# A change to a kernel

A Trainium2 kernel in Tile. Each change is traced through the code before it is run; then its result is given, and at the end why.

## The inputs

From the reference program:

~~~python
D_MODEL = 1024
BATCH = 1
SEQ = 256
DEPTH = 2
CHUNK = 64
Q_BLOCK = 128
ROPE_THETA = 500000.0
ROPE_FRACTION = 4
NORM_EPS = 1e-6
N_MIXERS = 2
DIFF_HEAD_DIM = 64
DIFF_HEADS = D_MODEL // (2 * DIFF_HEAD_DIM)
DIFF_V_DIM = 2 * DIFF_HEAD_DIM
DSA_HEAD_DIM = 64
DSA_HEADS = D_MODEL // DSA_HEAD_DIM
DSA_Q_RANK = D_MODEL // 4
IDX_HEADS = 8
IDX_DIM = 64
TOPK_MAX = 256
D_FF = 4 * D_MODEL
N_DIFF_LAYERS = (DEPTH + 1) // 2
N_DSA_LAYERS = DEPTH // 2
kernel_name = "hybrid_diffattn_dsa_chunk_causal"
_drawn_inputs = setup_inputs
def setup_inputs(seed: int = 0) -> dict:
    key = jax.random.key(seed)
    ks = iter(jax.random.split(key, 32))
    D = D_MODEL
    def nrm(shape, scale):
        return jax.random.normal(next(ks), shape, jnp.float32) * scale
    def gain(shape):
        return 1.0 + nrm(shape, 0.02)
    nA, nB = N_DIFF_LAYERS, N_DSA_LAYERS
    dsa_in = DSA_Q_RANK + 2 * DSA_HEADS * DSA_HEAD_DIM + IDX_DIM + IDX_HEADS
    x = nrm((BATCH, SEQ, D), 1.0)
    offset = jax.random.randint(next(ks), (BATCH, 1), 0, 4096, dtype=jnp.int32)
    positions = (offset + jnp.arange(SEQ, dtype=jnp.int32)[None, :]).astype(jnp.int32)
    return {
        "x": x,
        "positions": positions,
        "norm_mix": gain((DEPTH, D)),
        "norm_mlp": gain((DEPTH, D)),
        "mlp_w1": nrm((DEPTH, D, D_FF), D ** -0.5),
        "mlp_w2": nrm((DEPTH, D_FF, D), D_FF ** -0.5),
        "diff_w_in": nrm((nA, D, 6 * DIFF_HEADS * DIFF_HEAD_DIM), D ** -0.5),
        "diff_q_norm": gain((nA, DIFF_HEAD_DIM)),
        "diff_k_norm": gain((nA, DIFF_HEAD_DIM)),
        "diff_lam_q1": nrm((nA, DIFF_HEAD_DIM), 0.1),
        "diff_lam_k1": nrm((nA, DIFF_HEAD_DIM), 0.1),
        "diff_lam_q2": nrm((nA, DIFF_HEAD_DIM), 0.1),
        "diff_lam_k2": nrm((nA, DIFF_HEAD_DIM), 0.1),
        "diff_subln": gain((nA, DIFF_V_DIM)),
        "diff_w_out": nrm((nA, DIFF_HEADS * DIFF_V_DIM, D), (DIFF_HEADS * DIFF_V_DIM) ** -0.5),
        "dsa_w_in": nrm((nB, D, dsa_in), D ** -0.5),
        "dsa_cq_norm": gain((nB, DSA_Q_RANK)),
        "dsa_w_uq": nrm((nB, DSA_Q_RANK, DSA_HEADS * DSA_HEAD_DIM), DSA_Q_RANK ** -0.5),
        "dsa_w_uq_idx": nrm((nB, DSA_Q_RANK, IDX_HEADS * IDX_DIM), DSA_Q_RANK ** -0.5),
        "dsa_q_norm": gain((nB, DSA_HEAD_DIM)),
        "dsa_k_norm": gain((nB, DSA_HEAD_DIM)),
        "dsa_w_out": nrm((nB, DSA_HEADS * DSA_HEAD_DIM, D), (DSA_HEADS * DSA_HEAD_DIM) ** -0.5),
    }
def setup_inputs(seed=0):
    import zlib
    import numpy as np
    out = dict(_drawn_inputs(seed))
    spreads = {}
    factors = {'diff_q_norm': 2.858,
     'diff_k_norm': 3.072,
     'diff_lam_q1': 3.651,
     'diff_lam_k1': 7.949,
     'diff_subln': 2.973,
     'dsa_cq_norm': 4.811,
     'dsa_q_norm': 8.0,
     'dsa_k_norm': 8.0}
    for name, (base, spread) in spreads.items():
        noise = np.random.default_rng([zlib.crc32(name.encode()), seed]).standard_normal(out[name].shape)
        drawn = base * np.exp(spread * noise) if base else spread * noise
        out[name] = __import__('jax').numpy.asarray(drawn.astype(out[name].dtype))
    for name, factor in factors.items():
        out[name] = (out[name] * factor).astype(out[name].dtype)
    return out
~~~

## The kernel

This version passes the check below.

~~~python
import math
from contextlib import ExitStack
import numpy as np
import concourse.bass as bass
import concourse.tile as tile
from concourse import mybir
from concourse._compat import with_exitstack
F32 = mybir.dt.float32
F32R = mybir.dt.float32r
I32 = mybir.dt.int32
AF = mybir.ActivationFunctionType
OP = mybir.AluOpType
AX = mybir.AxisListType
D = 1024
S = 256
FF = 4096
EPS = 1e-6
BIG = 1.0e30
LAM_INIT = 0.8 - 0.6 * math.exp(-0.3 * 0)
RND = 12582912.0
C_NORM = 0
C_GT = 32
C_SUB = 36
C_CQ = 37
C_ROPE = 40
C_INV = 120
C_ID = 128
C_LAM = 256
C_END = 512
INV_FREQ = [1.0, 0.1939227432012558, 0.03760603070259094, 0.007292664609849453,
            0.0014142135623842478, 0.00027424818836152554, 5.3182957344688475e-05, 1.0313385246263351e-05]
PAUSE = {"idx scores 1": 1, "idx transposes 0": 1, "idx transposes 1": 36, "q1 transposes 0": 1,
         "out0": 1, "out1": 2, "out2": 24, "out3": 27}
@with_exitstack
def trunk(ctx: ExitStack, tc: tile.TileContext, x_in, pos_in, pack_in, wf, out):
    nc = tc.nc
    E = ctx.enter_context
    const = E(tc.tile_pool(name="const", bufs=1))
    wraw = E(tc.tile_pool(name="wraw", bufs=3))
    wsp = E(tc.tile_pool(name="wsp", bufs=4))
    act = E(tc.tile_pool(name="act", bufs=8))
    qkp = E(tc.tile_pool(name="qkp", bufs=8))
    sc = E(tc.tile_pool(name="sc", bufs=2))
    tiny = E(tc.tile_pool(name="tiny", bufs=4))
    psum = E(tc.tile_pool(name="psum", bufs=8, space=bass.MemoryType.PSUM))
    mm = nc.tensor.matmul
    def acc():
        return psum.tile([128, 512], F32, name="acc", bufs=4)
    def wk():
        return psum.tile([128, 512], F32, name="wk", bufs=4)
    x = [const.tile([128, D], F32, name=f"x{t}") for t in range(2)]
    pack = const.tile([128, C_END], F32, name="pack")
    posi = const.tile([128, 2], I32, name="posi")
    def load_x(t, n):
        nc.sync.dma_start(x[t][:, n * 512:(n + 1) * 512], x_in[t * 128:(t + 1) * 128, n * 512:(n + 1) * 512])
    nc.scalar.preload_act_table_set("trig_and_small")
    load_x(0, 0)
    nc.scalar.dma_start(pack[:, :C_LAM], pack_in[:, :C_LAM])
    nc.scalar.dma_start(posi, pos_in)
    ident = pack[:, C_ID:C_ID + 128]
    cmask = const.tile([128, 384], F32, name="cmask")
    vt = const.tile([128, 2, D], F32, name="vt")
    nc.vector.memset(vt[:, 0, :128], 0.0)
    nc.gpsimd.memset(cmask, 0.0)
    nc.gpsimd.memset(cmask[0:64, 64:128], BIG)
    nc.gpsimd.memset(cmask[0:64, 320:384], BIG)
    for _ in range(7):
        mm(wk()[:, :128], vt[:, 0, :128], vt[:, 0, :128], start=True, stop=True)
    def pause(stage):
        return PAUSE.get(stage, 0)
    side = []
    inside = [False]
    def advance(e, to_end=False):
        was, inside[0] = inside[0], True
        while e in side and (to_end or e[0] <= 0):
            try:
                e[0] = next(e[1])
            except StopIteration:
                side.remove(e)
        inside[0] = was
    def spawn(gen):
        e = [0, gen]
        side.append(e)
        advance(e)
        return e
    def need(*es):
        for e in es:
            advance(e, True)
    def tick():
        if not inside[0]:
            for e in list(side):
                e[0] -= 1
                advance(e)
    off = [0]
    def unit(cols=2048, dmas=1, pieces=1, between=None):
        raw = wraw.tile([128, 2048], F32, name="raw")
        hi = wsp.tile([128, 2048], F32R, name="whi")
        lo = wsp.tile([128, 2048], F32R, name="wlo")
        src = bass.AP(tensor=wf.tensor, offset=wf.offset + off[0], ap=[[cols, 128], [1, cols]])
        off[0] += 128 * cols
        step = cols // dmas
        for i in range(dmas):
            c = slice(i * step, (i + 1) * step)
            nc.sync.dma_start(raw[:, c], src[:, c])
            if between is not None and i == 0:
                between()
        step = cols // pieces
        for i in range(pieces):
            c = slice(i * step, (i + 1) * step)
            nc.scalar.activation(hi[:, c], raw[:, c], AF.Copy)
            nc.vector.tensor_tensor(lo[:, c], raw[:, c], hi[:, c].bitcast(F32), op=OP.subtract)
        return hi[:, :cols], lo[:, :cols]
    def mm3(ps, ah, al, wh, wl, first, last):
        mm(ps, ah, wh, start=first, stop=False)
        tick()
        mm(ps, ah, wl, start=False, stop=False)
        tick()
        mm(ps, al, wh, start=False, stop=last)
        tick()
    eps = const.tile([128, 1], F32, name="eps")
    nc.vector.memset(eps, EPS)
    tables = []
    def rsqrt(ss, parts, shape, scon=None):
        v = tiny.tile(shape, F32, name="rs_v")
        y = tiny.tile(shape, F32, name="rs_y")
        a = tiny.tile(shape, F32, name="rs_a")
        r = tiny.tile(shape, F32, name="rs_r", bufs=6)
        with tc.issue_after(tables[0]):
            for i, m in parts:
                nc.vector.tensor_scalar(v[i], ss[i], m, EPS, op0=OP.mult, op1=OP.add)
                nc.scalar.activation(y[i], ss[i], AF.Ln, bias=eps[:, 0:1], scale=m)
            nc.scalar.activation(y, y, AF.Exp, scale=-0.5)
        nc.vector.tensor_tensor(a, y, y, op=OP.mult)
        nc.vector.scalar_tensor_tensor(a, a, -0.5, v, op0=OP.mult, op1=OP.mult)
        if scon is not None:
            nc.vector.tensor_tensor(y, y, scon, op=OP.mult)
        nc.vector.scalar_tensor_tensor(r, a, 1.5, y, op0=OP.add, op1=OP.mult)
        return r
    def rsqrt_start(v, shape):
        y = tiny.tile(shape, F32, name="rs_y")
        a = tiny.tile(shape, F32, name="rs_a")
        nc.vector.tensor_scalar(y.bitcast(I32), v.bitcast(I32), -0.5, float(0x5f3759df),
                                op0=OP.mult, op1=OP.add)
        for _ in range(3):
            nc.vector.tensor_tensor(a, y, y, op=OP.mult)
            nc.vector.scalar_tensor_tensor(a, a, -0.5, v, op0=OP.mult, op1=OP.mult)
            nc.vector.scalar_tensor_tensor(y, a, 1.5, y, op0=OP.add, op1=OP.mult)
        return y
    def row_scale(need_s):
        ss = tiny.tile([128, 2], F32, name="rowss")
        for t in range(2):
            j = sc.tile([128, D], F32, name="qn")
            with tc.issue_after(behind[0]):
                nc.scalar.activation(j, x[t], AF.Square, accum_out=ss[:, t:t + 1])
        v = tiny.tile([128, 2], F32, name="rowv")
        nc.vector.tensor_scalar(v, ss, 1.0 / D, EPS, op0=OP.mult, op1=OP.add)
        s2 = tiny.tile([128, 2], F32, name="rows2")
        nc.vector.reciprocal(s2, v)
        s = None
        if need_s:
            s = const.tile([128, 2], F32, name=f"srow{need_s}")
            nc.vector.tensor_copy(s, rsqrt_start(v, [128, 2]))
        return s, s2
    def new_h():
        return [[act.tile([128, 4, 256], F32R, name="act") for _ in range(2)] for _ in range(2)]
    behind = []
    def make_h(h, gc, t, n, js=(0, 1)):
        hi, lo = h[n]
        for j in js:
            ps = wk()[:, :256]
            for i in range(2):
                c = n * 4 + j * 2 + i
                nc.tensor.transpose(ps[:, i * 128:(i + 1) * 128], x[t][:, c * 128:(c + 1) * 128], ident)
            ops = [((slice(None), j * 2 + i, slice(t * 128, t * 128 + 128)), ps[:, i * 128:(i + 1) * 128],
                    pack[:, gc + n * 4 + j * 2 + i:gc + n * 4 + j * 2 + i + 1]) for i in range(2)]
            for o, p, g in ops:
                behind[:] = [nc.scalar.activation(hi[o], p, AF.Copy, scale=g).ins]
            for o, p, g in ops:
                nc.vector.scalar_tensor_tensor(lo[o], p, g, hi[o].bitcast(F32), op0=OP.mult, op1=OP.subtract)
    def lhs(h, kt, t):
        hi, lo = h[kt // 4]
        c = slice(t * 128, t * 128 + 128)
        return hi[:, kt % 4, c], lo[:, kt % 4, c]
    def project(ps, h, parts, n):
        nk = sum(p[2] for p in parts)
        k0 = 0
        for wh, wl, cnt in parts:
            wh = wh.rearrange("p (k n) -> p k n", n=n)
            wl = wl.rearrange("p (k n) -> p k n", n=n)
            for t in range(2):
                for i in range(cnt):
                    k = k0 + i
                    ah, al = lhs(h, k, t)
                    mm3(ps[t], ah, al, wh[:, i], wl[:, i], k == 0, k == nk - 1)
            k0 += cnt
    def quad(us):
        return [(wh, wl, 4) for wh, wl in us]
    rc = const.tile([128, 2, 5, 16], F32, name="rc")
    rsn = const.tile([128, 2, 5, 16], F32, name="rsn")
    def rope_tables():
        ve = nc.gpsimd
        posf = const.tile([128, 2], F32, name="posf")
        ve.tensor_copy(posf, posi)
        shp = [128, 2, 8]
        ang = const.tile(shp, F32, name="ang")
        for t in range(2):
            ve.tensor_scalar(ang[:, t], pack[:, C_INV:C_INV + 8], posf[:, t:t + 1], None, op0=OP.mult)
        tp = const.tile(shp, F32, name="tp")
        n = const.tile(shp, F32, name="rn")
        nh = const.tile(shp, F32, name="rnh")
        def take(v, m, c):
            ve.tensor_scalar(tp, m, c, None, op0=OP.mult)
            ve.tensor_tensor(v, v, tp, op=OP.subtract)
        def whole(o, v, c):
            ve.tensor_scalar(o, v, c, RND, op0=OP.mult, op1=OP.add)
            ve.tensor_scalar(o, o, RND, None, op0=OP.subtract)
        two_pi = 2.0 * math.pi
        a2 = const.tile(shp, F32, name="a2")
        whole(a2, ang, 2.0 ** -24)
        take(ang, a2, 2.0 ** 24)
        c1 = math.floor(two_pi * 2 ** 9) / 2 ** 9
        c2 = math.floor((two_pi - c1) * 2 ** 21) / 2 ** 21
        whole(n, ang, 1.0 / two_pi)
        ve.tensor_scalar(nh, n, 1.0 / 2048, RND, op0=OP.mult, op1=OP.add)
        ve.tensor_scalar(nh, nh, RND, 2048.0, op0=OP.subtract, op1=OP.mult)
        nl = const.tile(shp, F32, name="rnl")
        ve.tensor_tensor(nl, n, nh, op=OP.subtract)
        for c in (c1, c2):
            take(ang, nh, c)
            take(ang, nl, c)
        take(ang, n, two_pi - c1 - c2)
        b1 = math.floor(two_pi * 2 ** 14) / 2 ** 14
        def wrap(v):
            whole(n, v, 1.0 / two_pi)
            take(v, n, b1)
            take(v, n, two_pi - b1)
        k24 = -0.8939688666801969
        kh = math.floor(k24 * 2 ** 12) / 2 ** 12
        b = const.tile(shp, F32, name="rb")
        ve.tensor_scalar(b, a2, kh, None, op0=OP.mult)
        wrap(b)
        ve.tensor_tensor(ang, ang, b, op=OP.add)
        take(ang, a2, kh - k24)
        wrap(ang)
        lim = 3.1415925
        ve.tensor_scalar(ang, ang, lim, -lim, op0=OP.min, op1=OP.max)
        sn = const.tile([128, 2, 16], F32, name="sn")
        cs = const.tile([128, 2, 16], F32, name="cs")
        hp = const.tile([128, 1], F32, name="hp")
        nc.gpsimd.memset(hp, math.pi / 2)
        nc.scalar.activation(sn[:, :, 0:8], ang, AF.Sin)
        nc.scalar.activation(b, ang, AF.Abs)
        last = nc.scalar.activation(cs[:, :, 0:8], b, AF.Sin, bias=hp[:, 0:1], scale=-1.0)
        with tc.issue_after(last.ins):
            tables.append(nc.scalar.preload_act_table_set("natural_log_exp_and_others").ins)
        ve.tensor_scalar(sn[:, :, 8:16], sn[:, :, 0:8], -1.0, None, op0=OP.mult)
        ve.tensor_copy(cs[:, :, 8:16], cs[:, :, 0:8])
        g = pack[:, C_ROPE:C_ROPE + 80].rearrange("p (a b) -> p a b", b=16)
        for t in range(2):
            ve.tensor_tensor(rc[:, t], g, cs[:, t][:, None, :].to_broadcast([128, 5, 16]), op=OP.mult)
            ve.tensor_tensor(rsn[:, t], g, sn[:, t][:, None, :].to_broadcast([128, 5, 16]), op=OP.mult)
    def rope(v, t, ty, ng, ns, eng):
        shape = [128, ng, ns, 16]
        xv = v.rearrange("p (g s) d -> p g s d", g=ng)
        t1 = sc.tile([128, 8, 16], F32, name="rp1")[:, :ng * ns].rearrange("p (g s) d -> p g s d", g=ng)
        t2 = sc.tile([128, 8, 16], F32, name="rp2")[:, :ng * ns].rearrange("p (g s) d -> p g s d", g=ng)
        if ng == 1:
            shape = [128, ns, 16]
            xv, t1, t2 = v, t1[:, 0], t2[:, 0]
            tabs = [r[:, t, ty][:, None, :].to_broadcast(shape) for r in (rc, rsn)]
            q = lambda a, lo, hi: a[:, :, lo:hi]
        else:
            tabs = [r[:, t, ty:ty + ng][:, :, None, :].to_broadcast(shape) for r in (rc, rsn)]
            q = lambda a, lo, hi: a[:, :, :, lo:hi]
        eng.tensor_tensor(t1, q(xv, 0, 16), tabs[0], op=OP.mult)
        eng.tensor_tensor(t2, q(xv, 0, 16), tabs[1], op=OP.mult)
        eng.tensor_tensor(q(xv, 0, 8), q(t1, 0, 8), q(t2, 8, 16), op=OP.add)
        eng.tensor_tensor(q(xv, 8, 16), q(t1, 8, 16), q(t2, 0, 8), op=OP.add)
    def qk_post(ps, m, scon, ty, ng, nq, gcols, nm):
        qn = sc.tile([128, 2, 512], F32, name="qn")
        ss = tiny.tile([128, 2, 8], F32, name="qkss")
        for t in range(2):
            nc.scalar.activation(qn[:, t], ps[t], AF.Copy)
            sq = sc.tile([128, 512], F32, name="sq")
            nc.scalar.activation(sq, qn[:, t], AF.Square)
            nc.vector.tensor_reduce(ss[:, t], sq.rearrange("p (h d) -> p h d", d=64), axis=AX.X, op=OP.add)
        every = slice(None)
        parts = [((every, t), m[:, t:t + 1]) for t in range(2)]
        rs = rsqrt(ss, parts, [128, 2, 8], scon)
        for t in range(2):
            o = qn[:, t].rearrange("p (h d) -> p h d", d=64)
            if nq < 8:
                nc.vector.tensor_tensor(o[:, nq:], o[:, nq:],
                                        rs[:, t, nq:][:, :, None].to_broadcast([128, 8 - nq, 64]), op=OP.mult)
            rope(o, t, ty, ng, 8 // ng, nc.vector)
        res = []
        for b in range(2):
            yield pause(f"{nm} transposes {b}")
            pt = wk()
            for i in range(2):
                for t in range(2):
                    c = b * 256 + i * 128
                    nc.tensor.transpose(pt[:, i * 256 + t * 128:i * 256 + t * 128 + 128],
                                        qn[:, t, c:c + 128], ident)
            o = qkp.tile([128, 2, 256], F32, name="qkT")
            nc.scalar.activation(o.rearrange("p a b -> p (a b)"), pt, AF.Copy,
                                 scale=pack[:, gcols[b]:gcols[b] + 1])
            res.append(o)
        return res + [rs]
    TS = (slice(0, 128), slice(128, 384))
    def dots(q, k):
        ps = [wk() for _ in range(2)]
        for t in range(2):
            for r in range(2):
                rows = slice(64 * r, 64 * r + 64)
                mm(ps[r][:, TS[t]], q[rows, t * 128:t * 128 + 128], k[rows, 0:128 * t + 128], start=True, stop=True)
        return ps
    def scores(qT, kT, i, mask):
        res = []
        for ps in dots(qT[:, i], kT[:, i]):
            s = sc.tile([128, 384], F32, name="s", bufs=6)
            mn = tiny.tile([128, 2], F32, name="mn", bufs=8)
            for t in range(2):
                nc.vector.tensor_tensor_reduce(s[:, TS[t]], ps[:, TS[t]], mask[:, TS[t]], 1.0, 3.0e38,
                                               op0=OP.add, op1=OP.min, accum_out=mn[:, t:t + 1])
            res.append((s, mn))
        return res
    def expo(s, mn, nsc, z):
        p = s
        nb = tiny.tile([128, 2], F32, name="nb", bufs=8)
        nc.vector.scalar_tensor_tensor(nb, mn, -1.0, nsc, op0=OP.mult, op1=OP.mult)
        for t in range(2):
            nc.scalar.activation(p[:, TS[t]], s[:, TS[t]], AF.Exp, bias=nb[:, t:t + 1], scale=nsc[:, t:t + 1],
                                 accum_out=z[t])
        return p
    def to_keys(p):
        pt = wk()
        for i in range(3):
            nc.tensor.transpose(pt[:, i * 128:(i + 1) * 128], p[:, i * 128:(i + 1) * 128], ident)
        o = sc.tile([128, 384], F32, name="aT", bufs=8)
        nc.scalar.activation(o, pt[:, :384], AF.Copy)
        return o
    def weighted(ps, c, w, aT, v, vc):
        mm(ps[:, c:c + w], aT[:, 0:128], v[:, 0, vc:vc + w], start=True, stop=True)
        mm(ps[:, c + w:c + 2 * w], aT[:, 128:256], v[:, 0, vc:vc + w], start=True, stop=False)
        mm(ps[:, c + w:c + 2 * w], aT[:, 256:384], v[:, 1, vc:vc + w], start=False, stop=True)
    def out_proj(o, us, h, gc, needs=((),) * 4):
        ps = [[acc() for _ in range(2)] for _ in range(2)]
        for u, (wh, wl) in enumerate(us):
            need(*needs[u])
            wh = wh.rearrange("p (k n) -> p k n", n=D)
            wl = wl.rearrange("p (k n) -> p k n", n=D)
            for n in range(2):
                for t in range(2):
                    c = slice(n * 512, n * 512 + 512)
                    for i in range(2):
                        k = u * 2 + i
                        ah, al = lhs(o, k, t)
                        mm3(ps[t][n], ah, al, wh[:, i, c], wl[:, i, c], k == 0, k == 7)
                    if u == 3:
                        for j in range(2):
                            c = slice(n * 512 + j * 256, n * 512 + j * 256 + 256)
                            nc.vector.tensor_tensor(x[t][:, c], ps[t][n][:, j * 256:j * 256 + 256], x[t][:, c],
                                                    op=OP.add)
                            make_h(h, gc, t, n, (j,))
    def mlp(h, after):
        NB = FF // 512
        us = {}
        y = None
        def up(b):
            u1 = [unit(pieces=4 if b < 2 else 2) for _ in range(2)]
            uh = act.tile([128, 4, 256], F32R, name="act")
            ul = act.tile([128, 4, 256], F32R, name="act")
            us[b] = (uh, ul)
            w = [tuple(a.rearrange("p (k n) -> p k n", n=256) for a in u) for u in u1]
            def group(ps, m, ks):
                wh, wl = w[m // 2]
                c = slice((m % 2) * 128, (m % 2) * 128 + 128)
                for k in ks:
                    hh, hl = h[k // 4][0][:, k % 4], h[k // 4][1][:, k % 4]
                    mm(ps, wh[:, k, c], hh, start=k == 0, stop=False)
                    mm(ps, wh[:, k, c], hl, start=False, stop=False)
                    mm(ps, wl[:, k, c], hh, start=False, stop=k == 7)
            def post(ps, m, cnt):
                r = sc.tile([128, 512], F32, name="sq")[:, :cnt * 256]
                q = sc.tile([128, 512], F32, name="on")[:, :cnt * 256]
                nc.scalar.activation(r, ps, AF.Relu)
                nc.vector.tensor_tensor(q, r, r, op=OP.mult)
                oh = uh[:, m:m + cnt].rearrange("p a b -> p (a b)")
                ol = ul[:, m:m + cnt].rearrange("p a b -> p (a b)")
                nc.scalar.activation(oh, r, AF.Square)
                nc.vector.tensor_tensor(ol, q, oh.bitcast(F32), op=OP.subtract)
            if b == 0:
                pss = [(acc() if m < 2 else wk())[:, :256] for m in range(4)]
                for kk in range(2):
                    for m in range(4):
                        group(pss[m], m, range(kk * 4, kk * 4 + 4))
                for m in range(4):
                    post(pss[m], m, 1)
            else:
                for mh in range(2):
                    ps = wk()
                    for m in range(2):
                        group(ps[:, m * 256:(m + 1) * 256], mh * 2 + m, range(8))
                    post(ps, mh * 2, 2)
        up(0)
        _, s2 = row_scale(0)
        for b in range(NB):
            if b + 1 < NB:
                up(b + 1)
            if y is None:
                y = [[acc() for _ in range(2)] for _ in range(2)]
            u2 = [tuple(a.rearrange("p (k n) -> p k n", n=D) for a in unit(pieces=2)) for _ in range(2)]
            uh, ul = us.pop(b)
            last = b + 1 == NB
            order = ([(t, u, n) for t in range(2) for n in range(2) for u in range(2)] if last else
                     [(t, u, n) for u in range(2) for t in range(2) for n in range(2)])
            for t, u, n in order:
                wh, wl = u2[u]
                for i in range(2):
                    k = u * 2 + i
                    c = slice(n * 512, n * 512 + 512)
                    tc_ = slice(t * 128, t * 128 + 128)
                    mm3(y[t][n], uh[:, k, tc_], ul[:, k, tc_], wh[:, i, c], wl[:, i, c],
                        b == 0 and k == 0, last and k == 3)
                if last and u == 1:
                    for j in range(2):
                        c = slice(n * 512 + j * 256, n * 512 + j * 256 + 256)
                        nc.vector.scalar_tensor_tensor(x[t][:, c], y[t][n][:, j * 256:j * 256 + 256],
                                                       s2[:, t:t + 1], x[t][:, c], op0=OP.mult, op1=OP.add)
                        after(t, n, j)
    h = new_h()
    make_h(h, C_NORM, 0, 0)
    ua = [unit(dmas=4, pieces=4, between=lambda: load_x(0, 1))]
    make_h(h, C_NORM, 0, 1)
    for n in range(2):
        load_x(1, n)
        make_h(h, C_NORM, 1, n)
    ua.append(unit(dmas=2, pieces=4))
    nc.sync.dma_start(pack[:, C_LAM:], pack_in[:, C_LAM:])
    srow, s2 = row_scale(1)
    rope_tables()
    s2c = const.tile([128, 2], F32, name="s2c0")
    nc.vector.tensor_scalar(s2c, s2, 1.0 / 64, None, op0=OP.mult)
    scon = const.tile([128, 2, 8], F32, name="scon0")
    nc.vector.tensor_scalar(scon[:, :, 0:4], srow[:, :, None].to_broadcast([128, 2, 4]), -0.125, None, op0=OP.mult)
    nc.vector.tensor_scalar(scon[:, :, 4:8], srow[:, :, None].to_broadcast([128, 2, 4]), -1.0, None, op0=OP.mult)
    lamd = tiny.tile([128, 2], F32, name="lamd")
    for i in range(2):
        j = sc.tile([128, 64], F32, name="lamj")
        a = C_LAM + 128 * i
        nc.vector.tensor_tensor_reduce(j, pack[:, a:a + 64], pack[:, a + 64:a + 128], 1.0, 0.0,
                                       op0=OP.mult, op1=OP.add, accum_out=lamd[:, i:i + 1])
    lame = tiny.tile([128, 2], F32, name="lame")
    with tc.issue_after(tables[0]):
        nc.scalar.activation(lame, lamd, AF.Exp)
    nlam = const.tile([128, 1], F32, name="nlam")
    nc.vector.tensor_tensor(nlam, lame[:, 1:2], lame[:, 0:1], op=OP.subtract)
    nc.vector.tensor_scalar(nlam, nlam, LAM_INIT, None, op0=OP.subtract)
    gsub = const.tile([128, 1], F32, name="gsub")
    nc.vector.tensor_scalar(gsub, pack[:, C_SUB:C_SUB + 1], 1.0 - LAM_INIT, None, op0=OP.mult)
    def v_part(half, h, srow):
        ps = [acc() for _ in range(2)]
        project(ps, h, quad(take()), 512)
        for t in range(2):
            nc.scalar.activation(vt[:, t, half * 512:half * 512 + 512], ps[t], AF.Copy, scale=srow[:, t:t + 1])
    o = new_h()
    def diff_probs(ps, res, nm):
        qT, kT, rs = yield from qk_post(ps, s2c, scon, 0, 2, 4, (C_GT, C_GT + 1), nm)
        zs = tiny.tile([128, 2, 2, 2], F32, name="zs")
        aTs = []
        sts = []
        for hh in range(2):
            yield pause(f"{nm} scores {hh}")
            sts.append(scores(qT, kT, hh, cmask))
        for hh in range(2):
            z, st = zs[:, hh], sts[hh]
            p = [expo(*st[c], rs[:, :, 2 * hh + c], [z[:, c, t:t + 1] for t in range(2)]) for c in range(2)]
            rz = tiny.tile([128, 2], F32, name="rz")
            nc.vector.reciprocal(rz, z[:, 1])
            w = tiny.tile([128, 2], F32, name="w")
            nc.vector.scalar_tensor_tensor(w, z[:, 0], nlam[:, 0:1], rz, op0=OP.mult, op1=OP.mult)
            a = p[0]
            for t in range(2):
                nc.vector.scalar_tensor_tensor(a[:, TS[t]], p[1][:, TS[t]], w[:, t:t + 1],
                                               p[0][:, TS[t]], op0=OP.mult, op1=OP.add)
            yield pause(f"{nm} keys {hh}")
            aTs.append(to_keys(a))
        res += [aTs, zs]
    def diff_out(j, aTs, zs):
        ops = wk()
        for hh in range(2):
            weighted(ops, hh * 256, 128, aTs[hh], vt, (2 * j + hh) * 128)
        sq = sc.tile([128, 512], F32, name="sq")
        nc.scalar.activation(sq, ops, AF.Square)
        ss = tiny.tile([128, 2, 2], F32, name="oss")
        nc.vector.tensor_reduce(ss.rearrange("p a b -> p (a b)"), sq.rearrange("p (h d) -> p h d", d=128),
                                axis=AX.X, op=OP.add)
        z1 = zs[:, :, 0, :]
        rz = tiny.tile([128, 2, 2], F32, name="orz")
        nc.vector.reciprocal(rz, z1)
        nc.vector.tensor_tensor(ss, ss, rz, op=OP.mult)
        nc.vector.tensor_tensor(ss, ss, rz, op=OP.mult)
        rs = rsqrt(ss, [((slice(None),) * 3, 1.0 / 128)], [128, 2, 2], rz)
        on = sc.tile([128, 512], F32, name="on")
        for i in range(4):
            c = slice(i * 128, (i + 1) * 128)
            nc.scalar.activation(on[:, c], ops[:, c], AF.Copy, scale=rs[:, i // 2, i % 2:i % 2 + 1])
        yield pause(f"out{j}")
        pt = wk()
        for i in range(4):
            c = slice(i * 128, (i + 1) * 128)
            nc.tensor.transpose(pt[:, c], on[:, c], ident)
        k = 2 * j
        oh = o[k // 4][0][:, k % 4:k % 4 + 2].rearrange("p a b -> p (a b)")
        ol = o[k // 4][1][:, k % 4:k % 4 + 2].rearrange("p a b -> p (a b)")
        nc.scalar.activation(oh, pt, AF.Copy, scale=gsub[:, 0:1])
        nc.vector.scalar_tensor_tensor(ol, pt, gsub[:, 0:1], oh.bitcast(F32), op0=OP.mult, op1=OP.subtract)
    ready = []
    def pair():
        return [unit(pieces=2) for _ in range(2)]
    def take():
        return ready.pop(0) if ready else pair()
    pr = [[] for _ in range(4)]
    probs, outs = [], []
    for j in range(4):
        ps = [acc() for _ in range(2)]
        project(ps, h, quad(take() if j else ua), 512)
        if j == 0:
            ready.append(pair())
        probs.append(spawn(diff_probs(ps, pr[j], f"a{j}")))
    for n in range(2):
        v_part(n, h, srow)
        for j in (2 * n, 2 * n + 1):
            need(probs[j])
            outs.append(spawn(diff_out(j, *pr[j])))
    h = new_h()
    out_proj(o, take() + take(), h, C_NORM + 8, [[e] for e in outs])
    h1 = new_h()
    mlp(h, lambda t, n, j: make_h(h1, C_NORM + 16, t, n, (j,)))
    h = h1
    cps = [acc() for _ in range(2)]
    uc = [unit(cols=1968, pieces=2), unit(cols=1680, pieces=2)]
    ready.append(pair())
    project([p[:, :328] for p in cps], h,
            [(*uc[0], 6), (uc[1][0][:, :656], uc[1][1][:, :656], 2)], 328)
    cqh = act.tile([128, 4, 256], F32R, name="act")
    cql = act.tile([128, 4, 256], F32R, name="act")
    cq = [(cqh, cql)]
    rc2 = const.tile([128, 2], F32, name="rc2")
    qcon = const.tile([128, 2, 8], F32, name="qcon")
    smask = const.tile([128, 384], F32, name="smask")
    srow, s2 = row_scale(2)
    s2c = const.tile([128, 2], F32, name="s2c1")
    scon = const.tile([128, 2, 8], F32, name="scon1")
    def compress():
        craw = sc.tile([128, 2, 328], F32, name="qn")
        pt = wk()
        for t in range(2):
            nc.scalar.activation(craw[:, t], cps[t][:, :328], AF.Copy)
            for k in range(2):
                nc.tensor.transpose(pt[:, k * 256 + t * 128:k * 256 + t * 128 + 128],
                                    craw[:, t, k * 128:(k + 1) * 128], ident)
        for k in range(2):
            g = pack[:, C_CQ + k:C_CQ + k + 1]
            p = pt[:, k * 256:(k + 1) * 256]
            nc.scalar.activation(cqh[:, k], p, AF.Copy, scale=g)
            nc.vector.scalar_tensor_tensor(cql[:, k], p, g, cqh[:, k].bitcast(F32), op0=OP.mult, op1=OP.subtract)
        return craw
    def index(craw):
        nc.vector.tensor_scalar(s2c, s2, 1.0 / 64, None, op0=OP.mult)
        nc.vector.tensor_scalar(scon, srow[:, :, None].to_broadcast([128, 2, 8]), -1.0, None, op0=OP.mult)
        ss = tiny.tile([128, 2, 2], F32, name="css")
        for t in range(2):
            j = sc.tile([128, 512], F32, name="sq")
            nc.scalar.activation(j[:, :256], craw[:, t, :256], AF.Square, accum_out=ss[:, t, 0:1])
            nc.scalar.activation(j[:, 256:320], craw[:, t, 256:320], AF.Square, accum_out=ss[:, t, 1:2])
        nc.vector.tensor_scalar(ss[:, :, 0], ss[:, :, 0], 0.25, None, op0=OP.mult)
        rs = rsqrt(ss, [((slice(None), t), s2c[:, t:t + 1]) for t in range(2)], [128, 2, 2],
                   srow[:, :, None].to_broadcast([128, 2, 2]))
        nc.vector.scalar_tensor_tensor(rc2, rs[:, :, 0], 1.0 / 64, rs[:, :, 0], op0=OP.mult, op1=OP.mult)
        nc.vector.tensor_scalar(qcon, rs[:, :, 0:1].to_broadcast([128, 2, 8]), -0.125, None, op0=OP.mult)
        widx = const.tile([128, 2, 8], F32, name="widx")
        kin = const.tile([128, 2, 2, 64], F32, name="kin")
        for t in range(2):
            nc.vector.tensor_scalar(widx[:, t], craw[:, t, 320:328], srow[:, t:t + 1], 8.0 ** -0.5 * 64.0 ** -0.5,
                                    op0=OP.mult, op1=OP.mult)
            nc.vector.tensor_scalar(kin[:, t, 0], craw[:, t, 256:320], rs[:, t, 1:2], None, op0=OP.mult)
            rope(kin[:, t, 0:1], t, 4, 1, 1, nc.vector)
            nc.vector.tensor_copy(kin[:, t, 1], kin[:, t, 0])
        yield pause("idx queries")
        ps = [wk() for _ in range(2)]
        project(ps, cq, [(uc[1][0][:, 656:], uc[1][1][:, 656:], 2)], 512)
        yield pause("idx keys")
        pt = wk()
        for t in range(2):
            nc.tensor.transpose(pt[:, t * 128:(t + 1) * 128], kin[:, t].rearrange("p a b -> p (a b)"), ident)
        kiT = const.tile([128, 256], F32, name="kiT")
        nc.scalar.activation(kiT, pt[:, :256], AF.Copy)
        qi = sc.tile([128, 2, 512], F32, name="qn")
        for t in range(2):
            nc.scalar.activation(qi[:, t], ps[t], AF.Copy, scale=rs[:, t, 0:1])
            rope(qi[:, t].rearrange("p (h d) -> p h d", d=64), t, 4, 1, 8, nc.vector)
        qiT = []
        for b in range(2):
            yield pause(f"idx transposes {b}")
            pt = wk()
            for i in range(2):
                for t in range(2):
                    nc.tensor.transpose(pt[:, i * 256 + t * 128:i * 256 + t * 128 + 128],
                                        qi[:, t, b * 256 + i * 128:b * 256 + i * 128 + 128], ident)
            a = qkp.tile([128, 2, 256], F32, name="qkT")
            nc.scalar.activation(a.rearrange("p a b -> p (a b)"), pt, AF.Copy)
            qiT.append(a)
        score = const.tile([128, 384], F32, name="score")
        for pair in range(4):
            yield pause(f"idx scores {pair}")
            for r, dp in enumerate(dots(qiT[pair // 2][:, pair % 2], kiT)):
                hd = 2 * pair + r
                rl = sc.tile([128, 384], F32, name="s", bufs=6)
                nc.scalar.activation(rl, dp[:, :384], AF.Relu)
                for t in range(2):
                    if hd == 0:
                        nc.vector.tensor_scalar(score[:, TS[t]], rl[:, TS[t]], widx[:, t, 0:1], None, op0=OP.mult)
                    else:
                        nc.vector.scalar_tensor_tensor(score[:, TS[t]], rl[:, TS[t]], widx[:, t, hd:hd + 1],
                                                       score[:, TS[t]], op0=OP.mult, op1=OP.add)
        nc.vector.memset(score[0:64, 64:128], -3.0e38)
        nc.vector.memset(score[0:64, 320:384], -3.0e38)
        MARK = -3.4e38
        for t in range(2):
            yield pause(f"idx choice {t}")
            for it in range(8):
                m8 = tiny.tile([128, 8], F32, name="m8")
                nc.vector.max(m8, score[:, TS[t]])
                nc.vector.match_replace(score[:, TS[t]], m8, score[:, TS[t]], MARK)
            nc.vector.tensor_scalar(smask[:, TS[t]], score[:, TS[t]], MARK, BIG, op0=OP.not_equal, op1=OP.mult)
    craw = compress()
    chosen = spawn(index(craw))
    kTs, qTs = [[], []], [[], []]
    def post(res, *a):
        res += yield from qk_post(*a)
    posts = []
    for n in range(2):
        ps = [acc() for _ in range(2)]
        project(ps, h, quad(take()), 512)
        posts.append(spawn(post(kTs[n], ps, s2c, scon, 3, 1, 0, (C_GT + 3, C_GT + 3), f"k{n}")))
    uq = [a.rearrange("p (k n) -> p k n", n=D) for a in unit(pieces=2)]
    for n in range(2):
        ps = [acc() for _ in range(2)]
        c = slice(n * 512, n * 512 + 512)
        for t in range(2):
            for k in range(2):
                ah, al = lhs(cq, k, t)
                mm3(ps[t], ah, al, uq[0][:, k, c], uq[1][:, k, c], k == 0, k == 1)
        posts.append(spawn(post(qTs[n], ps, rc2, qcon, 2, 1, 8, (C_GT + 2, C_GT + 2), f"q{n}")))
    o = new_h()
    def dsa_probs(half, out):
        need(chosen, posts[half], posts[2 + half])
        rs = qTs[half][2]
        z = tiny.tile([128, 8, 2], F32, name="dz")
        st = {}
        for p in range(5):
            yield pause(f"probs {half}{p}")
            if p < 4:
                st[p] = scores(qTs[half][p // 2], kTs[half][p // 2], p % 2, smask)
            if p > 0:
                for r, (s, mn) in enumerate(st.pop(p - 1)):
                    hd = 2 * p - 2 + r
                    e = expo(s, mn, rs[:, :, hd], [z[:, hd, t:t + 1] for t in range(2)])
                    rz = tiny.tile([128, 2], F32, name="rz")
                    nc.vector.reciprocal(rz, z[:, hd])
                    for t in range(2):
                        nc.vector.tensor_scalar(e[:, TS[t]], e[:, TS[t]], rz[:, t:t + 1], None, op0=OP.mult)
                    out.append(to_keys(e))
    def dsa_out(g, aTs):
        ops = wk()
        for p in range(2):
            c = p * 256
            for r in range(2):
                rows = slice(64 * r, 64 * r + 64)
                a = aTs[2 * p + r]
                vc = (4 * g + 2 * p + r) * 64
                mm(ops[rows, c:c + 256], vt[:, 0, vc:vc + 64], a[:, 0:256], start=True, stop=False)
                mm(ops[rows, c + 128:c + 256], vt[:, 1, vc:vc + 64], a[:, 256:384], start=False, stop=True)
        k = 2 * g
        oh = o[k // 4][0][:, k % 4:k % 4 + 2].rearrange("p a b -> p (a b)")
        ol = o[k // 4][1][:, k % 4:k % 4 + 2].rearrange("p a b -> p (a b)")
        nc.scalar.activation(oh, ops, AF.Copy)
        nc.vector.tensor_tensor(ol, ops, oh.bitcast(F32), op=OP.subtract)
    for half in range(2):
        aTs = []
        probs = spawn(dsa_probs(half, aTs))
        v_part(half, h, srow)
        need(probs)
        for i in range(2):
            dsa_out(2 * half + i, aTs[4 * i:4 * i + 4])
    h = new_h()
    out_proj(o, take() + take(), h, C_NORM + 24)
    def store(t, n, j):
        if (t, n) != (1, 1) and j == 0:
            return
        c = slice(n * 512 + (j * 256 if (t, n) == (1, 1) else 0), n * 512 + j * 256 + 256)
        nc.sync.dma_start(out[t * 128:(t + 1) * 128, c], x[t][:, c])
    mlp(h, store)
def _tiles(w):
    k, n = w.shape[0] // 128, w.shape[1]
    return w.reshape(k, 128, n).transpose(1, 0, 2).reshape(-1)
def _weights(i):
    parts = []
    w = i["diff_w_in"][0]
    q, k, v = w[:, :1024], w[:, 1024:2048], w[:, 2048:]
    def add(m, rows):
        for r in range(0, m.shape[0], rows):
            parts.append(_tiles(m[r:r + rows]))
    def a(j):
        add(np.concatenate([q[:, 256 * j:256 * j + 256], k[:, 256 * j:256 * j + 256]], axis=1), 512)
    def mlp(w1, w2):
        def up(b):
            for s in range(2):
                parts.append(_tiles(w1[:, 512 * b + 256 * s:512 * b + 256 * s + 256]))
        up(0)
        for b in range(8):
            if b < 7:
                up(b + 1)
            add(w2[512 * b:512 * b + 512], 256)
    a(0)
    a(1)
    a(2)
    a(3)
    add(v[:, :512], 512)
    add(v[:, 512:], 512)
    add(i["diff_w_out"][0], 256)
    mlp(i["mlp_w1"][0], i["mlp_w2"][0])
    w = i["dsa_w_in"][0]
    c = np.concatenate([w[:, :256], w[:, 2304:]], axis=1)
    parts.append(_tiles(c[:768]))
    parts.append(np.concatenate([_tiles(m).reshape(128, -1) for m in (c[768:], i["dsa_w_uq_idx"][0])], axis=1).reshape(-1))
    add(w[:, 256:768], 512)
    add(w[:, 768:1280], 512)
    parts.append(_tiles(i["dsa_w_uq"][0]))
    add(w[:, 1280:1792], 512)
    add(w[:, 1792:2304], 512)
    add(i["dsa_w_out"][0], 256)
    mlp(i["mlp_w1"][1], i["mlp_w2"][1])
    return np.concatenate(parts)
def _pack(i):
    p = np.zeros((128, C_END), np.float32)
    for n, name in ((0, "norm_mix"), (1, "norm_mlp")):
        for layer in range(2):
            c = C_NORM + 16 * layer + 8 * n
            p[:, c:c + 8] = i[name][layer].reshape(8, 128).T
    heads = [i[n][0] for n in ("diff_q_norm", "diff_k_norm", "dsa_q_norm", "dsa_k_norm")]
    for c, g in enumerate(heads):
        for r in (0, 64):
            p[r:r + 16, C_GT + c] = 1.0
            p[r + 16:r + 64, C_GT + c] = g[16:]
        p[:, C_ROPE + 16 * c:C_ROPE + 16 * c + 16] = g[:16]
    p[:, C_ROPE + 64:C_ROPE + 80] = 1.0
    p[:, C_SUB] = i["diff_subln"][0]
    p[:, C_CQ:C_CQ + 2] = i["dsa_cq_norm"][0].reshape(2, 128).T
    p[:, C_INV:C_INV + 8] = np.array(INV_FREQ, np.float32)
    p[:, C_ID:C_ID + 128] = np.eye(128, dtype=np.float32)
    for n, name in enumerate(("q1", "k1", "q2", "k2")):
        p[:, C_LAM + 64 * n:C_LAM + 64 * n + 64] = i["diff_lam_" + name][0]
    return p
def kernel(**inputs):
    import concourse.bacc as _bacc
    from concourse.bass_utils import run_bass_kernel_spmd as _run
    i = {k: np.ascontiguousarray(v) for k, v in inputs.items()}
    arrays = {
        "in_x": np.ascontiguousarray(i["x"][0]),
        "in_pos": np.ascontiguousarray(i["positions"][0].reshape(2, 128).T),
        "in_pack": _pack(i),
        "in_w": _weights(i),
    }
    nc = _bacc.Bacc("TRN2", target_bir_lowering=False, num_devices=1)
    args = [nc.dram_tensor(n, a.shape, mybir.dt.from_np(a.dtype), kind="ExternalInput").ap()
            for n, a in arrays.items()]
    args.append(nc.dram_tensor("out_0_dram", (S, D), F32, kind="ExternalOutput").ap())
    with tile.TileContext(nc) as tc:
        trunk(tc, *args)
    r = _run(nc, [arrays], core_ids=[0])
    return r.results[0]["out_0_dram"].reshape(1, S, D)
~~~

## The check

Each version is built for the chip and then run in the instruction-level simulator with its race detector on. The run must end, and the outputs must be finite and agree with the reference within bounds. A version can fail by a data race, a semaphore race, a deadlock, NaN or inf, wrong values, a read of memory that it has not written, or a refusal by the build. The simulator fills memory that was never written with NaN and refuses most reads of bytes that still belong to an earlier tile. Tile gives a tile its slot at its first write; tiles of one tag take their slots in the order in which the code first writes them, while other ready work may be reordered; a deadlock over slots is found when the kernel is built. The race detector takes semaphore waits and drains, with what follows from them, as order. Queue order serves between TensorE's matmuls and transposes, except in the row-tile case below; on another engine it does not order a compute instruction's write after an earlier compute instruction's read, whatever the distance. It also counts as data races, when nothing orders them, two engines on one PSUM bank and 32-partition quadrant, reads included; two matmuls from different row tiles of one tiling mode into one bank and quadrant; and two Pool instructions in which different Q7 cores both read or both write the same 16 partitions, the cores being counted from each operand's start partition. A wait on an engine's compute instruction covers its earlier compute instructions. Most reads of SBUF or PSUM bytes last written under another tensor's name are refused, padding included.

## Change 1, to the kernel above

~~~diff
--- before.py
+++ after.py
@@ -117,6 +117,16 @@
         tick()
         mm(ps, al, wh, start=False, stop=last)
         tick()
+    def mm3_rows(ps, lh, w, first, last):
+        for p in range(3):
+            for s in range(4):
+                for r in range(2):
+                    i = (s + 2 * r) % 4
+                    rows = slice(64 * r, 64 * r + 64)
+                    (ah, al), (wh, wl) = lh[i], w[i]
+                    mm(ps[i], (ah, ah, al)[p][rows], (wh, wl, wh)[p][rows],
+                       start=first and p == 0 and r == (0 if i < 2 else 1), stop=last and p == 2 and r == (1 if i < 2 else 0))
+                tick()
     eps = const.tile([128, 1], F32, name="eps")
     nc.vector.memset(eps, EPS)
     tables = []
@@ -350,6 +360,14 @@
             need(*needs[u])
             wh = wh.rearrange("p (k n) -> p k n", n=D)
             wl = wl.rearrange("p (k n) -> p k n", n=D)
+            if u < 3:
+                for i in range(2):
+                    k = u * 2 + i
+                    mm3_rows([ps[t][n] for t in range(2) for n in range(2)],
+                             [lhs(o, k, t) for t in range(2) for n in range(2)],
+                             [(wh[:, i, c], wl[:, i, c]) for t in range(2) for c in (slice(0, 512), slice(512, 1024))],
+                             k == 0, False)
+                continue
             for n in range(2):
                 for t in range(2):
                     c = slice(n * 512, n * 512 + 512)
@@ -413,6 +431,14 @@
             u2 = [tuple(a.rearrange("p (k n) -> p k n", n=D) for a in unit(pieces=2)) for _ in range(2)]
             uh, ul = us.pop(b)
             last = b + 1 == NB
+            if not last:
+                for k in range(4):
+                    wh, wl = u2[k // 2]
+                    mm3_rows([y[t][n] for t in range(2) for n in range(2)],
+                             [(uh[:, k, c], ul[:, k, c]) for c in (slice(0, 128), slice(128, 256)) for n in range(2)],
+                             [(wh[:, k % 2, c], wl[:, k % 2, c]) for t in range(2) for c in (slice(0, 512), slice(512, 1024))],
+                             b == 0 and k == 0, False)
+                continue
             order = ([(t, u, n) for t in range(2) for n in range(2) for u in range(2)] if last else
                      [(t, u, n) for u in range(2) for t in range(2) for n in range(2)])
             for t, u, n in order:
~~~

### Trace

1. The diff, hunk by hunk.
- Hunk 1 adds `mm3_rows`: 24 matmuls per call, each on 64 operand partitions (`rows`), into four PSUM tiles `ps[0..3]`, with one `tick()` per pair.
- Hunk 2, in `out_proj`: for `u < 3` the `mm3` loops are replaced by `mm3_rows` on the four `acc` tiles `ps[t][n]`, operands `lhs(o, k, t)` and `wh/wl[:, i, c]`; `u == 3` keeps the old path.
- Hunk 3, in `mlp`: for `b < 7` the down-projection uses `mm3_rows` on the four `acc` tiles `y[t][n]`, operands `uh/ul[:, k, c]` and `u2`; `b == 7` keeps the old path.
- No new pool, tag or buffer appears. The tick count changes.

2. One call of `mm3_rows` by hand, with `i = (s + 2*r) % 4`. For each `p` the order is:
- s=0: (r0, ps0), (r1, ps2)
- s=1: (r0, ps1), (r1, ps3)
- s=2: (r0, ps2), (r1, ps0)
- s=3: (r0, ps3), (r1, ps1)

Every pair (i, r) comes once per `p`. So each `ps[i]` gets ah·wh, ah·wl and al·wh over rows 0–63 and over rows 64–127, which is the sum that `mm3` forms over 128 rows.

3. Are the start flags right? For `i < 2` the first write is r=0 (s=0, s=1), and the code gives `r == 0`. For `i >= 2` the first write is r=1 (s=0, s=1), and the code gives `r == 1`. Each `acc` tile is `[128, 512]` F32, 2 KiB per partition, one whole bank, so each bank gets exactly one `start=True`, on its first write, over all four quadrants. Both callers pass `last=False`; the stop comes from the old path (`k == 7` in `out_proj`, `last and k == 3` in `mlp`). The flags are sound.

4. Do the three lists line up? In `out_proj` all three comprehensions run `t` outer and `n` or `c` inner: index 0 is (t0, n0), 1 is (t0, n1), 2 is (t1, n0), 3 is (t1, n1). `lhs(o, k, t)` repeats over `n`, and the weight columns `slice(0, 512)`, `slice(512, 1024)` follow `n`. In `mlp` the stationary list runs `c` (token half) outer and `n` inner, matching `y[t][n]`. `u2[k // 2]` with `[:, k % 2, c]` equals the old `u2[u]`, `i` for `k = u*2 + i`: k=0 gives u0,i0; k=3 gives u1,i1. The arithmetic pairs the same operands as before.

5. Are the operands legal? `ah[rows]` is `[64, 128]` F32R and `wh[rows]` is `[64, 512]` F32R, both starting at partition 0 or both at 64; the output is `[128, 512]` from partition 0. The Trainium skill, "TensorE: Matmul & The Clock Gate", states that the row of the tile position comes from the operands' start partition, at 0/32/64/96. So r=0 is row tile 0 and r=1 is row tile 64. Whether F32R has a further limit at 64 rows, the Trainium skill does not say; no printed line points to a refusal.

6. Who writes the operands first? `o` is written in `diff_out` or `dsa_out`; `need(*needs[u])` still stands above the new block and finishes `diff_out(u)`, which writes `k = 2u, 2u+1`. `uh, ul` come from `up(b)`, traced before `us.pop(b)`. `u2` is assigned above the new block. No read has moved ahead of its write.

7. Which banks do the two row tiles share? Take the first call in program order: layer 0 `out_proj`, u=0, i=0, k=0, `first=True`. Name the banks of `ps[0..3]` A, B, C, D.
- m1: row tile 0 → A, start
- m2: row tile 64 → C, start
- m3: row tile 0 → B, start
- m4: row tile 64 → D, start
- m5: row tile 0 → C
- m6: row tile 64 → A
- m7: row tile 0 → D
- m8: row tile 64 → B

Neighbours in a pair go to different banks, so m1/m2 and m3/m4 raise nothing. But m5 (row tile 0) writes bank C, partitions 0–127, which m2 (row tile 64) wrote three instructions earlier. m6 against m1, m7 against m4 and m8 against m3 have the same form. With p=1, m9 (row tile 0 → A) follows m6 (row tile 64 → A). Both tiles have 64 rows and 128 columns, hence one tiling mode, and all four quadrants coincide.

8. What orders m2 before m5? The Trainium skill, "PSUM — Partial Sum Buffer", states that different row tiles cannot access one bank at the same time, that software must synchronise them, and that such a pair raised the collision error when measured. The check accepts queue order between TensorE instructions except across row tiles, and it names this pair as a data race, with no allowance for distance. Only a semaphore wait or a drain counts. `mm3_rows` holds neither. Tile gives two TensorE writes into one PSUM tile queue order alone; the passing `dots` keeps clear by `ps = [wk() for _ in range(2)]` and `ps[r]`, one tile per row tile.

9. Could an incidental wait cover m2? m5 reads `lh[2]` and `w[2]`: `lhs(o, 0, 1)` hi, already read by m2's other half, and `wh[:, 0, 0:512]`, already read by m1. Any wait it carries is on ScalarE or VectorE writers of `o` or the weights, and those writers do not depend on m2. The `tick()` after m2 and m4 only counts down the pauses of the `diff_out` generators, whose transposes wait on ScalarE's `on`, not on anything that follows from m2. In the `mlp` calls `side` is empty and `tick()` inserts nothing: b=0, k=0 repeats m1–m8 on `y`, as do b=3 and b=6, k=3. The cross-tile writes into one bank stay unordered in every call.

10. The tick count. Old: per `u`, 2·2·2 calls of `mm3` at 3 ticks, 24 ticks. New: per `u`, 2 calls at 3·4 ticks, 24 ticks. This corrects the last line of step 1: the count per `u` is unchanged, so the pauses `"out2": 24` and `"out3": 27` expire at the same places, and `need` forces the rest.

11. Slots. All four `acc` tiles are now first written within m1–m4, in the order ps0, ps2, ps1, ps3. The tag has `bufs=4`. The earlier `acc` holders are the `v_part` tiles, released by ScalarE copies into `vt` traced earlier, and in `mlp` the `pss[0..1]` of `up(0)`, released by `post`. None of these releases depends on the new matmuls, so no slot cycle forms. The `wsp` units are consumed in the same order as before.

12. Weighing. Flags, indices, first writes and slots close by steps 3, 4, 6 and 11. A refusal of the 64-row F32R matmul has no support in the printed lines. The fault of steps 7–9 holds on every schedule: matmuls from row tile 0 and row tile 64 accumulate into one bank and the same quadrants with no wait between them. The forecast is a data race, first met in layer 0's `out_proj` at u=0, k=0, when m5 writes `ps[1][0]` after m2.

Verdict before the run: it fails with a data race (chance of passing: 5 in 100).

### Result

The version failed with a data race.

~~~text
PsumBankConflict: PSUM bank conflict (core 0): PE WRITE(acc_1348) and the earlier PE WRITE(acc_1348) both use PSUM bank 7, partitions 0-31, and nothing orders them: the earlier instruction is PE instruction #433 and engine PE is only synchronized with PE instructions through #419. PSUM collision: two Tensor Engine matmuls from different row tiles (stationary operands at SBUF partitions 64 and 0, tiling mode 64x128) write the same PSUM bank quadrant (partitions 0-127 and 0-127) without ordering. The PE array runs different row tiles of one tiling mode concurrently; on trn2 this is NRT error 1004 (PSUM_COLLISION) at 4 or more fp32 columns per matmul and silently wrong sums at 1-2 columns.
Prior Instruction I-1351 :  PE Matmult out=[dt.float32@acc_1348_set:[[512, 128], [1, 512]]] in=[dt.float32r@whi_1315_set+131072:[[2048, 64], [1, 512]], dt.float32r@act_304_set+65664:[[1024, 64], [1, 128]]] start_tensor_calc=True stop_tensor_calc=False tile_size=(64, 128) tile_position=(64, 0) 
Current Instruction I-1354 :  PE Matmult out=[dt.float32@acc_1348_set:[[512, 128], [1, 512]]] in=[dt.float32r@whi_1315_set:[[2048, 64], [1, 512]], dt.float32r@act_304_set+128:[[1024, 64], [1, 128]]] start_tensor_calc=False stop_tensor_calc=False tile_size=(64, 128) tile_position=(0, 0) 
~~~

## Trying a fix

Steps 7 to 9 found this: I-1351 is m2 (row tile 64) and I-1354 is m5 (row tile 0), both on `ps[2]`, acc_1348, bank 7. Instruction #433 lies past #419. Each bank's row-tile change needs a wait; a VectorE read of that bank supplies it on any schedule.

~~~diff
--- before.py
+++ after.py
@@ -118,14 +118,20 @@
         mm(ps, al, wh, start=False, stop=last)
         tick()
+    seen = const.tile([128, 4], F32, name="seen")
     def mm3_rows(ps, lh, w, first, last):
-        for p in range(3):
-            for s in range(4):
-                for r in range(2):
-                    i = (s + 2 * r) % 4
-                    rows = slice(64 * r, 64 * r + 64)
-                    (ah, al), (wh, wl) = lh[i], w[i]
-                    mm(ps[i], (ah, ah, al)[p][rows], (wh, wl, wh)[p][rows],
-                       start=first and p == 0 and r == (0 if i < 2 else 1), stop=last and p == 2 and r == (1 if i < 2 else 0))
-                tick()
+        for half in range(2):
+            if half or not first:
+                for i in range(4):
+                    nc.vector.tensor_copy(seen[:, i:i + 1], ps[i][:, 0:1])
+            for p in range(3):
+                for s in range(2):
+                    for g in range(2):
+                        i = s + 2 * g
+                        r = (half + g) % 2
+                        rows = slice(64 * r, 64 * r + 64)
+                        (ah, al), (wh, wl) = lh[i], w[i]
+                        mm(ps[i], (ah, ah, al)[p][rows], (wh, wl, wh)[p][rows],
+                           start=first and p == 0 and half == 0, stop=last and p == 2 and half == 1)
+                    tick()
     eps = const.tile([128, 1], F32, name="eps")
     nc.vector.memset(eps, EPS)
~~~

Between row tiles each bank is read by `tensor_copy`, which waits for its last matmul; the next matmul there overwrites the column read, so it waits for the copy. Neighbours in a pair still use different row tiles and banks. Start flags and 12 ticks per call hold. The risks are a refusal of a read before `stop`, or of 32 more bytes per partition in a nearly full SBUF. The skill's PSUM page allows the synchronised partial read, so passing is likelier. Chance of passing: 80 in 100.

The patched version stopped with an error in the simulator.

~~~text
RuntimeError: Attempt to read from psum tensor acc_1347 but that data is in the middle of an accumulation group. 
~~~

### A second try, on top of the first

The message shows no row-tile conflict; the first patch fell short in its means. Its cause stands, but the simulator refuses the read that supplied the wait: acc_1347 "is in the middle of an accumulation group". The new `tensor_copy` reads `ps[i][:, 0:1]` before the second half, when each bank has had one `start=True` and, since both callers pass `last=False`, no stop; later calls would read the same open group. So the wait must come without a PSUM read. A zero product from the old row tile reads `seen[rows, i:i + 1]`; VectorE's `memset` of that column waits for it; a zero product from the new row tile reads the column and waits for the `memset`. Both products write column 0 of the bank, so queue order places them between its real products. Columns 128 to 255 of `cmask` stay zero and serve as the stationary operand.

~~~diff
--- before.py
+++ after.py
@@ -119,9 +119,16 @@
         tick()
     seen = const.tile([128, 4], F32, name="seen")
+    nc.vector.memset(seen, 0.0)
     def mm3_rows(ps, lh, w, first, last):
         for half in range(2):
             if half or not first:
                 for i in range(4):
-                    nc.vector.tensor_copy(seen[:, i:i + 1], ps[i][:, 0:1])
+                    r = (half + i // 2) % 2
+                    old = slice(64 - 64 * r, 128 - 64 * r)
+                    new = slice(64 * r, 64 * r + 64)
+                    z = seen[:, i:i + 1]
+                    mm(ps[i][:, 0:1], cmask[old, 128:256], z[old], start=False, stop=False)
+                    nc.vector.memset(z, 0.0)
+                    mm(ps[i][:, 0:1], cmask[new, 128:256], z[new], start=False, stop=False)
             for p in range(3):
                 for s in range(2):
~~~

Every row-tile change in a bank now runs through matmul, `memset`, matmul, each step a true dependence through SBUF, while all products of one bank keep queue order. No open group is read. Adding zero changes no sum, and both `start` flags are false, so no written bit is cleared. Plain F32 matmuls on 64 rows already pass in `dots`. The remaining risks are a one-column F32 product inside an F32R group and a later fault so far hidden; both look small. Chance of passing: 83 in 100.

The patched version passed the check.

The run confirms that the zero products and the `memset` supply the order the check asks for, and that no open group is read; the patched version was not run on a chip. It cures the fault and keeps both blocks on paired row tiles. The cost is a wait in each bank at each half but the first of a group. Reversing the halves in alternate calls would drop those between calls.

## Why change 1 failed

The check decides: two matmuls from different row tiles of one tiling mode may not write one PSUM bank and quadrant without a wait or drain. Before the change `mm3` took all 128 operand partitions in each matmul, so no second row tile came into these banks.

The first try met another rule: the simulator refuses a read of PSUM data whose accumulation group has started and not stopped. The Trainium skill, "PSUM — Partial Sum Buffer", states that hardware allows such a read when it is synchronised, so that refusal belongs to the check.

The same page states that software must synchronise row tiles, that colliding ones raised error 1004, and that matmuls start and complete in program order. Whether two writes three instructions apart overlap on a chip is therefore not settled (not run).

The trace in hindsight. Steps 7 and 8 decided it.

Step 1, "The tick count changes", is false: there are 24 ticks per `u` and 48 per `b`, before and after. Step 10 corrected it for `u`.

Step 9, "already read by m2's other half", is false: m2 reads partitions 64–127 of `lhs(o, 0, 1)`, and m5 is the first read of partitions 0–63. The step's conclusion stands, as the first message shows.

Step 11's list of earlier `acc` holders is incomplete: `pss` takes two of the four slots in `mlp`, so the other two of `y` come from `out_proj`'s tiles, released by the `tensor_tensor` adds into `x`. Those adds are traced earlier, so its conclusion is not affected.

The failing run settles step 5's doubt: the 64-row float32r matmul builds, with `tile_size=(64, 128)`. The patched version passed with both callers and their operand lists unchanged, which bears out step 4. It rewrote the start flags of `mm3_rows`, so step 3's were not run to a result; nor was the conflict in the `mlp` block.

To carry over. When a change splits a matmul's contraction into row tiles, list for each PSUM tile which row tiles write it. Two row tiles of one tiling mode in one bank and quadrant need a wait, a drain or separate PSUM tiles; staggering them in the queue does not count as order. A wait placed inside an open accumulation group must not come from a read of that group, which the simulator refuses.
